# A change to a kernel

A Trainium2 kernel in raw Bass. Each change is traced through the code before it is run; then its result is given, and at the end why.

## The inputs

From the reference program:

~~~python
D_MODEL = 1024
BATCH = 1
SEQ = 512
DEPTH = 2
GRID_W = 64
CTX_LEN = 256
N_MIXERS = 2
RMS_EPS = 1e-6
RW_HEAD = 64
RW_WIDTH = D_MODEL
RW_HEADS = RW_WIDTH // RW_HEAD
W_LORA = 64
A_LORA = 64
RW_IN_COLS = 4 * RW_WIDTH + 2 * (W_LORA + A_LORA)
RW_MIX_COLS = 3 * RW_WIDTH + 2 * (W_LORA + A_LORA)
GN_EPS = 64e-5
DA_HEADS = 8
DA_HEAD = 64
DA_VHEAD = 2 * DA_HEAD
DA_QW = DA_HEADS * 2 * DA_HEAD
DA_VW = DA_HEADS * DA_VHEAD
DA_GW = DA_VW
DA_IN_COLS = 2 * DA_QW + DA_VW + DA_GW
SUBLN_EPS = 1e-5
ROPE_THETA = 10000.0
ROPE_FREQS = DA_HEAD // 4
Q_BLOCK = 128
N_A = (DEPTH + 1) // 2
N_B = DEPTH // 2
EPS = 1e-6
N_MOD = 9
GROUP_W = 256
MIX_W = 4 * GROUP_W
FNET_HEADS = 4
FNET_HD = GROUP_W // FNET_HEADS
MLA_HEADS = 4
QK_NOPE = 64
QK_ROPE = 32
AXIS_ROPE = QK_ROPE // 2
V_HD = 64
Q_RANK = 192
KV_RANK = 128
ROPE_BASE = 10000.0
SGU_HEADS = 4
SGU_HD = GROUP_W // SGU_HEADS
SGU_CHUNK = 128
POOL_WINDOWS = (2, 4, 8, 16)
POOL_GROUPS = len(POOL_WINDOWS)
D_FF = 2816
OFF_F = 0
def setup_inputs(seed=0):
    out = dict(first_inputs(seed))
    for name, value in second_inputs(seed + 1).items():
        if name != "x":
            out[name + "_2"] = value
    return out
def setup_inputs(seed=0):
    import zlib
    import numpy as np
    out = dict(_drawn_inputs(seed))
    spreads = {}
    factors = {'norm_g': 6.042,
     'rw_w2': 44.588,
     'rw_a0': 7.036,
     'rw_a2': 7.198,
     'rw_gn_g': 64.0,
     'rw_gn_b': 64.0,
     'da_qn': 42.377,
     'da_kn': 49.826,
     'da_lam': 8.0,
     'da_subln': 177.336,
     'ctx_2': 64.0,
     'c_ctx_2': 20.191,
     'g_ffn1_2': 21.368,
     'g_q_2': 200.0,
     'w_uq_2': 10.314,
     'g_kv_2': 200.0,
     'g_sgu_2': 29.208,
     'b_sgu_2': 200.0,
     's_pool_2': 22.52,
     'g_ffn2_2': 22.216,
     'rw_kk': 6.877,
     'b_ada_2': 8.0,
     'w13_ffn1_2': 4.157,
     'w2_ffn1_2': 4.194,
     'g_mix_2': 6.58,
     'w_in_2': 2.972,
     'w_fnet_2': 23.799,
     'w_ukv_2': 3.398,
     'w_sgu_2': 8.0,
     'w_pool_2': 8.0,
     'w_out_2': 2.939,
     'w13_ffn2_2': 4.161,
     'w2_ffn2_2': 4.17}
    for name, (base, spread) in spreads.items():
        noise = np.random.default_rng([zlib.crc32(name.encode()), seed]).standard_normal(out[name].shape)
        drawn = base * np.exp(spread * noise) if base else spread * noise
        out[name] = jnp.asarray(drawn.astype(out[name].dtype))
    for name, factor in factors.items():
        out[name] = (out[name] * factor).astype(out[name].dtype)
    return out
~~~

## The kernel

This version passes the check below. Parts that the changes do not touch are left out, as marked.

~~~python
import math
from contextlib import ExitStack
import concourse.bass as bass
import numpy as np
from concourse import mybir
from concourse.alu_op_type import AluOpType as ALU
F32 = mybir.dt.float32
F32R = mybir.dt.float32r
ACT = mybir.ActivationFunctionType
AX = mybir.AxisListType.X
P = 128
D = 1024
# ... lines 13 to 16 left out
NB = T // P
CH = 64
NCH = T // CH
HD = 64
# ... lines 21 to 30 left out
LATC = LAT // CH
ORDER = (
# ... lines 33 to 35 left out
def constant_tables():
    t = {}
    row, col = np.arange(P)[:, None], np.arange(P)[None, :]
    t["ident"] = (row == col).astype(np.float32)
    t["head_ones"] = (row // HD == col // HD).astype(np.float32)
    t["ones"] = np.ones((P, P), np.float32)
    def rotation(n, half, start=0):
# ... lines 43 to 50 left out
    t["rot_mla"] = rotation(96, 8, HD)
    t["eps"] = np.tile(np.array([1e-6, 1e-5, 64e-5, 1e-12, 0, 0, 0, 0], np.float32), (P, 1))
    return t
def wkv_tables():
    t = {}
    row, col = np.arange(P)[:, None] % CH, np.arange(CH)[None, :]
# ... lines 57 to 66 left out
    t["chunk_reset"] = np.tile((np.arange(T) % CH != 0).astype(np.float32), (P, 1))
    return t
def phase_tables():
# ... lines 70 to 84 left out
    c = np.arange(HD)
    ang = 2 * np.pi * ((c[:, None] * c[None]) % HD) / HD
    z = np.zeros((HD, HD))
    cs = [np.block([[m, z], [z, m]]) for m in (np.cos(ang), np.sin(ang))]
    t["dft_head"] = np.concatenate(cs, 1).astype(np.float32)
    for name, L in (("dft_lat", LAT), ("dft_ctx", CTX)):
        i = np.arange(L)
        a = 2 * np.pi * ((i[:, None] * i[None]) % L) / L
        s = 1.0 / math.sqrt(L * HD)
        both = np.stack([np.cos(a) * s, -np.sin(a) * s], 0).reshape(2, L // P, P, L)
        t[name] = both.transpose(2, 0, 1, 3).reshape(P, -1).astype(np.float32)
    inv_count = np.zeros((P, 2, T), np.float32)
    for g, w in enumerate((2, 4, 8, 16)):
        for c0, L in BOTH:
            i = np.arange(L)
            lo_, hi_ = np.clip(i - w // 2, 0, L), np.clip(i - w // 2 + w, 0, L)
            inv_count[HD * (g % 2):HD * (g % 2) + HD, g // 2, c0:c0 + L] = 1.0 / (hi_ - lo_)
# ... lines 102 to 104 left out
    out, at = {}, 0
# ... lines 106 to 121 left out
SIGNALS = (
# ... lines 123 to 125 left out
    "da_gate_ready", "da_w_ready0", "da_w_ready1", "dve_order", "exps_ready", "g_done", "g_ready", "gate_normed",
# ... lines 127 to 142 left out
    "w_ready0", "w_ready1", "x_ready", "xz_done", "y2_done", "y2_ready", "y_done", "y_ready", "z_done", "z_masked",
)
SHARED = {
# ... lines 146 to 176 left out
    "da_hat_ready": "y_done",
    "da_normed_ready": "y2_done",
# ... lines 179 to 218 left out
        self.name, self.base, self.per = name, 1, 1
    def at(self, i, k):
        return self.per * i + (self.base + k)
# ... lines 222 to 224 left out
    def mark(self, ins, sig=None):
        sig = sig or self.own
        ins.then_inc(sig.h, 1)
        self.count[sig] = self.count.get(sig, 0) + 1
        return sig
    def __call__(self, ins, sig=None):
        sig = self.mark(ins, sig)
        self.eng.wait_ge(sig.h, sig.at(self.i, self.count[sig]))
    def end(self, before={}):
        for sig, n in self.count.items():
# ... lines 235 to 237 left out
    def __init__(self, K, C, at, buf, sum_banks, pair=False):
        self.K, self.C, self.at, self.buf, self.sum_banks, self.pair = K, C, at, [b[:, 0:C] for b in buf], sum_banks, pair
        self.parts = BOTH if C == T else ((0, C // 2), (C // 2, C // 2))
        self.adds = KT - 3 if pair else KT - 2
        sig = K.sig
# ... lines 243 to 279 left out
        at = self.sum_at(p) + t[0]
# ... lines 281 to 291 left out
        mm, PS, ones = self.K.nc.tensor.matmul, self.K.PS, self.K.const("ones")[:, 0:1]
# ... lines 293 to 315 left out
class Kernel:
    def __init__(self, nc, stack, dram):
# ... lines 318 to 329 left out
        self.PS = stack.enter_context(nc.psum_tensor("banks", [P, 8 * PSUM_BANK], F32))
# ... lines 331 to 359 left out
    def sig(self, name, per=1):
        s = self.signals[name]
        s.per = per
        return s
# ... lines 364 to 370 left out
        at, n = self.const_at[name]
        return self.consts[:, at:at + n]
    def par(self, name):
        at, n = PARAM_AT[name]
# ... lines 375 to 378 left out
        out, at = [], 0
# ... lines 380 to 391 left out
        two = lambda k: slice(2 * k, 2 * k + 2)
# ... lines 393 to 406 left out
        bank = lambda b, n=512: PS[:, b * 512:b * 512 + n]
        row_bank, rstd_bank = bank(6, P), 4
        turn_bank = lambda s: bank((3, 7)[s % 2], P)
        mm, tt = nc.tensor.matmul, nc.vector.tensor_tensor
        sig = self.sig
# ... lines 412 to 645 left out
        sig, mm = self.sig, nc.tensor.matmul
# ... lines 647 to 649 left out
        bank = lambda m, c0, n: PS[:, 2 * (m % 4) * 512 + c0:2 * (m % 4) * 512 + c0 + n]
# ... lines 651 to 768 left out
    def ffn(self, layer, which, segs, m, gain, tag, following):
# ... lines 770 to 839 left out
        half = self.small[:, 32:48].rearrange("p (k c) -> p k c", c=2)
        tt, stt, mm = nc.vector.tensor_tensor, nc.vector.scalar_tensor_tensor, nc.tensor.matmul
        bank = lambda b, n=H: PS[:, b * 512:b * 512 + n]
        spans = [(0, C)] if C <= 512 else [(0, H), (H, H)]
        sig = self.sig
# ... lines 845 to 850 left out
        sil_ready, g_ready, ghi, glo = sig("silu_a_ready0"), sig("g_full_ready0"), sig("g_hi_ready0"), sig("g_lo_ready")
# ... lines 852 to 869 left out
        with nc.Block() as block:
# ... lines 871 to 884 left out
            def _(pe):
# ... lines 886 to 895 left out
                def plain_group(u):
                    q = begin["g", u]
                    quads = [(0, A11, A12, 0), (0, A21, A22, 2), (1, A11, A12, 1), (1, A21, A22, 3)]
                    for n in range(4):
                        take_bank(bank_no("g", u, n), *((sil_ready, 2 * u + n + 1) if n < 2 else (g_ready, 2 * u + n - 1)))
# ... lines 901 to 978 left out
            def _(act):
# ... lines 980 to 993 left out
                def g_high(u):
                    act.wait_ge(g_ready.h, g_ready.at(0, 2 * u + 2))
# ... lines 996 to 1008 left out
                def after(n):
# ... lines 1010 to 1023 left out
                    elif strassen and part == P6:
                        done()
                        act.wait_ge(g_ready.h, g_ready.at(0, 2 * u - 1))
# ... lines 1027 to 1029 left out
                    elif strassen and part == P7:
                        done()
                        act.wait_ge(g_ready.h, g_ready.at(0, 2 * u))
# ... lines 1033 to 1072 left out
            def _(dve):
# ... lines 1074 to 1089 left out
                def gated(u, h, value):
                    g = SG[u % 2][:, h * H:h * H + H]
                    dve.wait_ge(sil_ready.h, sil_ready.at(0, 2 * u + h + 1))
                    tt(g, g, value, ALU.mult).then_inc(g_ready.h, 1)
# ... lines 1094 to 1202 left out
        self.advance(2 * FT, sil_ready, g_ready)
        self.advance(FT, ghi, glo)
        self.advance(6 * KT + 1, out_done)
    def ffn_sevens(self, layer, which, m, gain, tag, following):
# ... lines 1207 to 1286 left out
        half = self.small[:, 32:48].rearrange("p (k c) -> p k c", c=2)
        tt, stt, mm = nc.vector.tensor_tensor, nc.vector.scalar_tensor_tensor, nc.tensor.matmul
        bank = lambda b, n=H: PS[:, b * 512:b * 512 + n]
        sig = self.sig
# ... lines 1291 to 1296 left out
        sil_ready, g_ready, ghi, glo, g_sums = sig("silu_a_ready0"), sig("g_full_ready0"), sig("g_hi_ready0"), sig("g_lo_ready"), sig("g_sums_made")
        banks, released, release, freed = {}, [-1] * 8, [None] * 8, {}
# ... lines 1299 to 1302 left out
        for q, (unit, part) in enumerate(slots):
# ... lines 1304 to 1311 left out
            elif kind == "g" and part == 0 and unit not in sevens:
                for x in range(4):
                    allot((unit, x), q, q + 3, *((sil_ready, 2 * u + x + 1) if x < 2 else (g_ready, 2 * u + x - 1)))
# ... lines 1315 to 1333 left out
        with nc.Block() as block:
# ... lines 1335 to 1456 left out
            def _(act):
# ... lines 1458 to 1475 left out
                def g_high(u):
                    act.wait_ge(g_ready.h, g_ready.at(0, 2 * u + 2))
# ... lines 1478 to 1508 left out
                def after(n):
# ... lines 1510 to 1523 left out
                    elif unit in sevens and kind == "g" and part == P6:
                        done()
                        act.wait_ge(g_ready.h, g_ready.at(0, 2 * u - 1))
# ... lines 1527 to 1530 left out
                    elif unit in sevens and kind == "g" and part == P7:
                        done()
                        act.wait_ge(g_ready.h, g_ready.at(0, 2 * u))
# ... lines 1534 to 1580 left out
            def _(dve):
# ... lines 1582 to 1602 left out
                def gated(u, h, value):
                    g = SG[u % RAW][:, h * H:h * H + H]
                    dve.wait_ge(sil_ready.h, sil_ready.at(0, 2 * u + h + 1))
                    tt(g, g, value, ALU.mult).then_inc(g_ready.h, 1)
# ... lines 1607 to 1751 left out
        self.advance(2 * FT, sil_ready, g_ready)
# ... lines 1753 to 1781 left out
        some, more, lo, h0, h1, wlo = self.overlay("rwkv", [
            ("rw_x_hi", 6 * T, y), ("rw_x_hi2", 2 * T, land), ("rw_x_lo", KT * T, 0), ("rw_w_hi0", KT * P, land + 2 * T),
            ("rw_w_hi1", KT * P, land + 2 * T + KT * P), ("rw_w_lo", 4096, KT * T)])
# ... lines 1785 to 1789 left out
    def rwkv(self):
# ... lines 1791 to 1793 left out
        mask_kb, mask_bb = self.const("mask_kb"), self.const("mask_bb").rearrange("p (x n) -> p x n", n=CH)
        levels = self.const("levels").rearrange("p (l n) -> p l n", n=2 * CH)
        two = lambda ap: ap.rearrange("p (d n) -> p d n", d=2)
        chunks = lambda ap: ap.rearrange("p (c n) -> p c n", n=CH)
# ... lines 1798 to 1816 left out
        with_own, without = (E2[:, 0, :, 1:65], E2[:, 1, :, 0:64]), (E2[:, 0, :, 0:64], E2[:, 1, :, 1:65])
# ... lines 1818 to 1821 left out
        MK = [t.rearrange("p (b h d w n) -> p b h d w n", b=3, h=2, d=2, w=2) for t in (MK0, MK1)]
        XR = [t.rearrange("p (b d w h n) -> p b d w h n", b=3, d=2, w=2, h=2) for t in (XR0, XR1)]
        As = [t.rearrange("p (h b d n) -> p h b d n", h=2, b=3, d=2) for t in (As0, As1)]
        GK = [t.rearrange("p (b d h x n) -> p b d h x n", b=3, d=2, h=2, x=2) for t in (GK0, GK1)]
# ... lines 1826 to 1828 left out
        Vt = [t.rearrange("p (b h n) -> p b h n", b=3, h=2) for t in (Vt0, Vt1)]
        EPc = [self.small[:, 400 + 24 * s:424 + 24 * s].rearrange("p (c b d) -> p c b d", c=2, d=2) for s in range(2)]
        kstd, krec, ostd, orec = (self.small[:, 448 + 12 * s:460 + 12 * s] for s in range(4))
        more = self.small[:, 64:64 + 56].rearrange("p (i n) -> p i n", n=7)
        pair = self.par("pair").rearrange("p (i n) -> p i n", n=12)
        bank = lambda b, n=512: PS[:, b * 512:b * 512 + n]
        banks2 = lambda b: PS[:, b * 512:b * 512 + 1024].rearrange("p (h n) -> p h n", n=512)
        half = lambda x: slice(HD * x, HD * x + HD)
        tok = lambda ch: slice(ch * CH, ch * CH + CH)
        bds = [(b, d) for b in range(3) for d in range(2)]
        tiles = [(x, y) for x in range(2) for y in range(2)]
        sig = self.sig
        w_ready, lw_ready, pads, more_ready = [sig(n, 16) for n in ("pair_w_ready", "pair_w_ready_r", "pair_w_ready_v", "pair_w_ready_g")], sig("lora_w_ready", 16), sig("pads_zeroed"), sig("pair_params_ready")
        proj_done, u_copied, gate_ready = sig("proj_done", 4), sig("u_copied", 3), sig("gate_silu_ready")
        lora_done, rates_ready, fac_ready = sig("lora_done", 4), sig("rates_ready", 4), sig("rate_gains_ready", 2)
        ls_ready, exp_ready = sig("log_decay_ready", 2), sig("exps_ready", 4)
        k_ready, r_ready, v_ready = sig("k_ready"), sig("r_ready"), sig("v_ready")
        ksq_ready, kss_done, kstd_ready = sig("k_square_ready"), sig("k_sum_done"), sig("k_norm_ready")
        krec_ready, kbc_done, kkn_ready = sig("k_rstd_ready"), sig("k_rstd_broadcast", 2), sig("k_normed")
        bsq_ready, bsum_done, streams, bon_ready = sig("bonus_ready"), sig("bonus_sum_done"), sig("streams_ready"), sig("bonus_taken")
        am_done, am_masked = sig("am_done", 24), sig("am_masked", 6)
        as_done, as_ready = sig("as_done", 8), sig("as_ready", 2)
        mk_copied, mk_masked = sig("mk_copied", 6), sig("mk_masked", 6)
        x_ready, z_done, z_masked, xz_done = sig("x_ready", 12), sig("z_done", 40), sig("z_masked", 10), sig("xz_done", 40)
# ... lines 1853 to 1860 stand in the diff
        oscan_done, o_ready, osum_done = sig("o_scan_done", 2), sig("o_ready"), sig("o_sum_done")
        o_centred, osq_ready, ovar_done, ostd_ready = sig("o_centred"), sig("o_square_ready"), sig("o_var_done"), sig("o_std_ready")
        orec_ready, obc_done, o_scaled = sig("o_rstd_ready"), sig("o_rstd_broadcast", 2), sig("o_scaled")
        pair_done = sig("pair_done")
        shifted_in, tanh_ready = sig("lora_shifted"), sig("lora_tanh_ready")
        ada_ready, ada_rest = [sig(f"ada_w_ready{s}", 16) for s in range(4)], sig("ada_w_rest", 16)
        rows_done, rows_copied, turned, cols_taken = sig("ada_row_done0", 4), sig("ada_row_copied0"), sig("ada_transposed0"), sig("ada_columns_taken")
        ada_added, back = sig("ada_tile_out0"), sig("residual_loaded", 64)
        w_hi, w_lo, y_stashed, y_back = sig("rw_w_hi", 4), sig("rw_w_lo", 4), sig("y_stashed", 16), sig("y_back", 16)
        ADA = 8
        HK = KT // 2
        in_k = lambda t: t.rearrange("p (k n) -> p k n", n=512)
        ada_at = [in_k(t) for t in (self.HN[:, 0:4096], self.mixer_span(4096, 8192), W_[:, 2048:4096], rest[:, 2048:6144])]
        ada_late = in_k(rest[:, 0:2048])
        ada_tile = lambda n: self.dram["ada_w0"][4 + n] if n < 2 else self.dram["ada_w1"][n - 2]
        ada_w = lambda n, kt: ada_at[n % 4][:, kt] if n % 4 != 2 or kt < HK else ada_late[:, kt - HK]
# ... lines 1877 to 1883 left out
        mm, tt, stt = nc.tensor.matmul, nc.vector.tensor_tensor, nc.vector.scalar_tensor_tensor
# ... lines 1885 to 1889 left out
        with nc.Block() as block:
# ... lines 1891 to 1933 left out
            def _(pool):
# ... lines 1935 to 1938 left out
                for i in range(PAIRS):
                    for j in range(3):
                        for e in range(2):
                            raw = MK[e][:, j].rearrange("p h d w n -> p h (d w n)")
                            pool.wait_ge(mk_copied.h, mk_copied.at(i, 2 * j + e + 1))
                            nc.gpsimd.tensor_tensor(raw, raw, mask_kb.unsqueeze(1).broadcast_to([P, 2, 256]), ALU.mult).then_inc(mk_masked.h, 1)
                    for e in range(2):
                        pool.wait_ge(mk_masked.h, mk_masked.at(i, 5 + e))
                        both = MK[e][:, :, :, 0, 1], MK[e][:, :, :, 1, 1]
                        nc.gpsimd.tensor_tensor(both[0], both[0], both[1], ALU.add).then_inc(mk_summed.h, 1)
            @block.tensor
            def _(pe):
# ... lines 1951 to 1963 left out
                def lora(i, w):
                    for c0, n in BOTH:
                        for d in range(2):
                            b = lora_bank(i, 2 * w + d)
                            ins = mm(PS[:, b * 512 + c0:b * 512 + c0 + n], W2[HD * d:HD * d + HD, w * P:w * P + P],
                                     LW[HD * d:HD * d + HD, w, c0:c0 + n], start=True, stop=True)
# ... lines 1970 to 1978 left out
                def head_stats(b, src, done):
                    for n in range(NB):
                        ins = mm(bank(b)[:, 2 * n:2 * n + 2], src[:, n * P:n * P + P], blk[:, 0:P:HD], start=True, stop=True)
                    ins.then_inc(done.h, 1)
                    yield 1.3
                def broadcast(b, stat, done):
                    for n in range(NB):
                        for h in range(2):
                            ins = mm(PS[half(h), b * 512 + n * P:b * 512 + n * P + P], stat[:, 2 * n + h:2 * n + h + 1].broadcast_to([P, HD]),
# ... lines 1988 to 2080 left out
                def first_products(i, e, j):
                    for q in range(4):
                        d, src, ba, col = q % 2, (kb, bb)[q // 2], 4 * e + 2 * (q // 2), 128 * (q % 2)
                        for h, c in tiles:
                            t = tok(2 * (3 * e + j) + c)
                            ins = mm(bank(ba + h)[half(c), col:col + 2 * CH].rearrange("p (w n) -> p w n", w=2),
# ... lines 2087 to 2089 left out
                def inverse_seed(i, e):
                    for n, (b, d) in enumerate(bds):
                        for h, c in tiles:
                            t = tok(2 * (3 * e + b) + c)
                            ins = mm(bank(4 * e + 2 + h)[half(c), n * CH:n * CH + CH], Kt[half(h), d, t], bb[half(h), d, t],
# ... lines 2095 to 2097 left out
                def level_z(i, e):
                    for n, (b, d) in enumerate(bds):
                        for c, h in tiles:
                            ins = mm(bank(4 * e + c)[half(h), n * CH:n * CH + CH], As[e][half(c), h, b, d], XR[e][half(c), b, d, 0, h],
# ... lines 2102 to 2104 left out
                def level_t(i, e):
                    for n, (b, d) in enumerate(bds):
                        ins = nc.tensor.transpose(bank(4 * e + 2, 768)[:, n * P:n * P + P],
                                                  XR[e][:, b, d, 0].rearrange("p h n -> p (h n)"), ident)
                    ins.then_inc(t_done.h, 1)
                def level_xz(i, e):
                    for n, (b, d) in enumerate(bds):
                        for h, c in tiles:
                            ins = mm(bank(4 * e + h)[half(c), n * CH:n * CH + CH], Ts[e][half(h), b, d, c], Zs[e][half(h), c, b, d],
                                     start=True, stop=True)
                            if n == 5:
                                ins.then_inc(xz_done.h, 1)
                def time_major(i, e, b):
                    sl = slice((3 * e + b) * P, (3 * e + b + 1) * P)
                    for n, src in enumerate((Kt[:, 0, sl], Kt[:, 1, sl], v[:, sl])):
                        ins = nc.tensor.transpose(bank(4 * e + 2)[:, n * P:n * P + P], src, ident)
                    ins.then_inc(tr_done.h, 1)
                def time_major_hats(i, e, bs, bnk):
                    for m, b in enumerate(bs):
                        sl = slice((3 * e + b) * P, (3 * e + b + 1) * P)
                        for n, src in enumerate((kb[:, 0, sl], kb[:, 1, sl], bb[:, 0, sl], bb[:, 1, sl])):
                            ins = nc.tensor.transpose(bank(bnk + m)[:, n * P:n * P + P], src, ident)
                    ins.then_inc(hat_done.h, 1)
# ... lines 2128 to 2134 stand in the diff
                def y_products(i, e, bs, done):
                    ns = [(b, d, h) for b in bs for d in range(2) for h in range(2)]
# ... lines 2137 to 2143 stand in the diff
                def transitions(i, e):
                    for n, (b, d) in enumerate(bds):
                        for c, h in tiles:
                            mm(bank(4 * e + c)[half(h), n * CH:n * CH + CH], GK[e][half(c), b, d, h, 1], kbb[e][half(c), b, 2 + d, h],
                               start=True, stop=True)
                        for c, h in tiles:
                            mm(bank(4 * e + 2 + c)[half(h), n * CH:n * CH + CH], kbb[e][half(c), b, d, h], Vt[e][half(c), b, h],
                               start=True, stop=False)
                        for c, h in tiles:
                            ins = mm(bank(4 * e + 2 + c)[half(h), n * CH:n * CH + CH], kbb[e][half(c), b, 2 + d, h],
                                     GK[e][half(c), b, d, h, 0], start=False, stop=True)
                            if n == 5:
                                ins.then_inc(mn_done.h, 1)
                def outputs(i):
                    for e in range(2):
# ... lines 2159 to 2162 left out
                        for b in range(3):
                            for c, h in tiles:
                                mm(bank(2 + c)[half(h), b * CH:b * CH + CH], Vt[e][half(c), b, h], MK[e][half(c), b, h, 0, 1],
                                   start=True, stop=False)
                            for d in range(2):
                                for c, h in tiles:
                                    ins = mm(bank(2 + c)[half(h), b * CH:b * CH + CH], GK[e][half(c), b, d, h, 0], XR[e][half(c), b, d, 1, h],
# ... lines 2170 to 2173 left out
                        for n, (b, d) in enumerate(bds):
                            for c, h in tiles:
                                ins = mm(bank(4 + c)[half(h), n * CH:n * CH + CH], GK[e][half(c), b, d, h, 1], XR[e][half(c), b, d, 1, h],
# ... lines 2177 to 2180 left out
                def blocks_of(i):
# ... lines 2182 to 2184 left out
                        for e in range(2):
                            if j:
                                pe.wait_ge(am_masked.h, am_masked.at(i, 2 * (j - 1) + e + 1))
                                pe.wait_ge(mk_copied.h, mk_copied.at(i, 2 * (j - 1) + e + 1))
                            elif e:
                                pe.wait_ge(bon_ready.h, bon_ready.at(i, 1))
                            first_products(i, e, j)
                    for e in range(2):
                        pe.wait_ge(am_masked.h, am_masked.at(i, 4 + e + 1))
                        inverse_seed(i, e)
                    for l in range(5):
                        for e in range(2):
                            if l == 0:
                                pe.wait_ge(as_ready.h, as_ready.at(i, e + 1))
                            pe.wait_ge(x_ready.h, x_ready.at(i, 2 * l + e + 1))
                            level_z(i, e)
# ... lines 2201 to 2207 stand in the diff
                            pe.wait_ge(t_ready.h, t_ready.at(i, 2 * l + e + 1))
                            level_xz(i, e)
                            if l <= 2:
                                time_major(i, e, l)
                            if l == 3:
                                pe.wait_ge(mk_masked.h, mk_masked.at(i, 5 + e))
                                g_products(i, e)
                            if l == 4:
                                time_major_hats(i, e, (0, 1), 4 * e + 2)
                    for e in range(2):
                        pe.wait_ge(x_ready.h, x_ready.at(i, 10 + e + 1))
                        y_products(i, e, (0, 1), y_done)
                    for e in range(2):
                        pe.wait_ge(hat_ready.h, hat_ready.at(i, e + 1))
# ... lines 2222 to 2229 stand in the diff
                    pe.wait_ge(block_ready.h, block_ready.at(i, 1))
                    owed = -sum(next(fill) for _ in range(3))
                    pe.wait_ge(block_ready.h, block_ready.at(i, 2))
                    for n, (s, d) in enumerate(steps):
                        if n >= 2:
                            pe.wait_ge(state_ready.h, state_ready.at(i, n - 1))
                        to, before = ORDER[d][s], ORDER[d][s - 1]
                        for h in range(2):
                            mm(bank(d)[half(h), 0:CH], Mst[half(h), to % 2, to // 2, d], Nall[half(h), before % 2, before // 2, d],
                               start=True, stop=True).then_inc(scan_done.h, 1)
                        owed += 1.3 if i + 1 < PAIRS else 0.8
                        while d and owed > 0:
                            owed -= next(fill, 3)
                    pe.wait_ge(state_ready.h, state_ready.at(i, 22))
                    for c in range(NCH):
                        ds_ = [d for d in range(2) if ORDER[d][0] != c]
                        for d in ds_:
                            before = ORDER[d][ORDER[d].index(c) - 1]
                            for h in range(2):
                                ins = mm(PS[half(h), CH * c:CH * c + CH], Nall[half(h), before % 2, before // 2, d], Rt[half(h), d, tok(c)],
# ... lines 2250 to 2275 left out
            def _(act):
# ... lines 2277 to 2295 left out
                def deviations(gn):
                    act.wait_ge(ovar_done.h, ovar_done.at(gn, 1))
                    nc.scalar.activation(ostd, bank(2, 12), ACT.Sqrt, bias=eps[:, 2:3], scale=1.0 / HD).then_inc(ostd_ready.h, 1)
# ... lines 2299 to 2330 left out
                def blocks_of(i):
                    for j in range(3):
                        for e in range(2):
                            act.wait_ge(am_done.h, am_done.at(i, 4 * (2 * j + e) + 4))
                            nc.scalar.copy(MK[e][:, j].rearrange("p h d w n -> p h (d w n)"), banks2(4 * e)[:, :, 0:256]).then_inc(mk_copied.h, 1)
                    for e in range(2):
                        act.wait_ge(as_done.h, as_done.at(i, 4 * e + 4))
                        nc.scalar.copy(As[e].rearrange("p h b d n -> p h (b d n)"), banks2(4 * e + 2)[:, :, 0:384]).then_inc(as_ready.h, 1)
                    for l in range(5):
                        for e in range(2):
                            act.wait_ge(t_done.h, t_done.at(i, 2 * l + e + 1))
                            nc.scalar.copy(Ts[e].rearrange("p b d c n -> p (b d c n)"), bank(4 * e + 2, 768)).then_inc(t_ready.h, 1)
                        for e in range(2):
                            if l <= 2:
                                act.wait_ge(tr_done.h, tr_done.at(i, 2 * l + e + 1))
                                nc.scalar.copy(GK[e][:, l, :, :, 1].rearrange("p d h n -> p (d h) n"),
                                               bank(4 * e + 2, 2 * P).rearrange("p (x n) -> p x n", n=HD))
# ... lines 2348 to 2355 stand in the diff
                        src, dst = banks2(bnk) if n == 2 else bank(bnk).unsqueeze(1), kbb[e][:, b:b + n]
                        act.wait_ge(hat_done.h, hat_done.at(i, m))
                        act.wait_ge(xz_done.h, xz_done.at(i, 32 + 4 * e + 4))
                        nc.scalar.copy(dst[:, :, 0:2].rearrange("p b x h n -> p b (x h n)"), src[:, :, 0:2 * P])
                        nc.scalar.mul(dst[:, :, 2:4].rearrange("p b x h n -> p b (x h n)"), src[:, :, 2 * P:4 * P], -1.0).then_inc(hat_ready.h, 1)
                    for e in range(2):
# ... lines 2362 to 2368 stand in the diff
                        if i > 1:
                            act.wait_ge(y_stashed.h, y_stashed.at(i - 2, 16))
                        nc.scalar.copy(Y[i][:, 3 * e * P:3 * (e + 1) * P].rearrange("p (b c n) -> p c b n", c=2, n=CH),
                                       banks2(2)[:, :, 0:192].rearrange("p c (b n) -> p c b n", n=CH)).then_inc(o_copied.h, 1)
                act.wait_ge(pads.h, pads.at(0, 1))
                act.wait_ge(more_ready.h, more_ready.at(0, 1))
                act.wait_ge(shifted_in.h, shifted_in.at(0, 1))
                nc.scalar.activation(LW[:, 0, :], LW[:, 0, :], ACT.Tanh).then_inc(tanh_ready.h, 1)
                streams_of(0, None)
                for i in range(PAIRS):
                    blocks_of(i)
                    if i + 1 < PAIRS:
                        streams_of(i + 1, i - 1 if i else None)
                centred_squares(PAIRS - 2)
                take_rows(0)
# ... lines 2384 to 2396 left out
            def _(dve):
# ... lines 2398 to 2418 left out
                def centre(gn, L):
                    dve.wait_ge(osum_done.h, osum_done.at(gn, 1))
                    L(stt(Y[gn], bank(2, T), -1.0 / HD, Y[gn], ALU.mult, ALU.add), o_centred)
# ... lines 2422 to 2432 left out
                def receptance_terms(i, e, L):
                    dve.wait_ge(o_done.h, o_done.at(i, 8 * e + 8))
                    for c in range(2):
                        Rc = Rt[:, :, 3 * e * P:3 * (e + 1) * P].rearrange("p d (b c n) -> p c b d n", c=2, n=CH)[:, c]
                        L.mark(tt(Rc, Rc, banks2(4)[:, c, 0:384].rearrange("p (b d n) -> p b d n", b=3, d=2), ALU.add),
# ... lines 2438 to 2524 left out
                def blocks_of(i, L):
                    heads = lambda m: m.unsqueeze(1).broadcast_to([P, 2, *m.shape[1:]])
                    for j in range(3):
                        for e in range(2):
                            dve.wait_ge(am_done.h, am_done.at(i, 4 * (2 * j + e) + 4))
                            src = banks2(4 * e + 2)
                            L(tt(XR[e][:, j].rearrange("p d w h n -> p h (d w) n"), src[:, :, 0:256].rearrange("p h (x n) -> p h x n", n=CH),
                                 heads(mask_bb), ALU.mult), am_masked)
                            if j == 2:
                                X_ = XR[e].rearrange("p b d w h n -> p (b d) w h n")[:, :, 0]
                                L.mark(tt(X_, X_, eye.unsqueeze(1).unsqueeze(1).broadcast_to([P, 6, 2, CH]), ALU.add), x_ready)
                    for l in range(5):
                        for e in range(2):
                            dve.wait_ge(z_done.h, z_done.at(i, 4 * (2 * l + e) + 4))
                            L.mark(tt(Zs[e].rearrange("p c b d n -> p c b (d n)"), banks2(4 * e)[:, :, 0:384].rearrange("p c (b n) -> p c b n", b=3),
                                      levels[:, l].unsqueeze(1).unsqueeze(1).broadcast_to([P, 2, 3, 2 * CH]), ALU.mult), z_masked)
                            if i + 1 < PAIRS and (l, e) in ((2, 0), (3, 0), (4, 0), (4, 1)):
                                remainder(i + 1, (K_, R_)[l // 4], (l - 2) % 2 if l < 4 else e, L)
                        for e in range(2):
# ... lines 2544 to 2549 stand in the diff
                    for e in range(2):
                        dve.wait_ge(mn_done.h, mn_done.at(i, 4 * e + 4))
                        part = lambda t: t[:, :, 3 * e:3 * e + 3].rearrange("p c b d n -> p c (b d) n")
                        of = lambda b: banks2(b)[:, :, 0:384].rearrange("p c (x n) -> p c x n", n=CH)
                        L.mark(tt(part(Mst), of(4 * e), eye.unsqueeze(1).unsqueeze(1).broadcast_to([P, 2, 6, CH]), ALU.add))
                        ep = EPc[i % 2][:, :, 3 * e:3 * e + 3].rearrange("p c b d -> p c (b d)").unsqueeze(3).broadcast_to([P, 2, 6, CH])
                        L.mark(tt(part(Nall), of(4 * e + 2), ep, ALU.mult), block_ready)
                def scan_of(i, fill, L):
                    due = next(fill)
                    for n, (s, d) in enumerate(steps):
                        dve.wait_ge(scan_done.h, scan_done.at(i, 2 * n + 2))
                        c, b = ORDER[d][s] % 2, ORDER[d][s] // 2
                        L.mark(stt(Nall[:, c, b, d], bank(d)[:, 0:CH], EPc[i % 2][:, c, b, d:d + 1], Nall[:, c, b, d], ALU.mult, ALU.add), state_ready)
                        while due <= n:
                            due = next(fill, 99)
                    dve.wait_ge(o_copied.h, o_copied.at(i, 2))
                    dve.wait_ge(oscan_done.h, oscan_done.at(i, 2))
                    L(tt(Y[i], Y[i], bank(0, T), ALU.add), o_ready)
# ... lines 2568 to 2594 left out
        self.advance(PAIRS, w_hi, w_lo, *w_ready, lw_ready, proj_done, u_copied, gate_ready, lora_done, rates_ready, fac_ready, ls_ready,
                     exp_ready, k_ready, r_ready, v_ready, ksq_ready, kss_done, kstd_ready, krec_ready, kbc_done, kkn_ready,
                     bsq_ready, bsum_done, streams, bon_ready, am_done, am_masked, mk_copied, mk_masked, as_done, as_ready, x_ready, z_done, z_masked, xz_done,
                     t_done, t_ready, tr_done, tm_ready, hat_done, hat_ready, g_done, g_ready, y_done, y_ready, y2_done,
                     y2_ready, mn_done, block_ready, o_done, o_copied, rt_ready, mk_summed, scan_done, state_ready, oscan_done, o_ready,
                     osum_done, o_centred, osq_ready, ovar_done, ostd_ready, orec_ready, obc_done, o_scaled, pair_done)
    def diff_attention(self, gain, shift, scale_by):
# ... lines 2602 to 2606 left out
        scale = HD ** -0.5
# ... lines 2608 to 2620 left out
        AT = AT.rearrange("p (s t n) -> p s t n", s=2, n=P)
# ... lines 2622 to 2637 left out
        bank = lambda b, n=512: PS[:, b * 512:b * 512 + n]
# ... lines 2639 to 2645 left out
        half = lambda c: slice(HD * c, HD * c + HD)
        mm, tt, stt = nc.tensor.matmul, nc.vector.tensor_tensor, nc.vector.scalar_tensor_tensor
        sig = self.sig
# ... lines 2649 to 2682 left out
        at, n_rope = self.phase_at["rope_da"]
        with nc.Block() as block:
            @block.sync
            def _(sp):
# ... lines 2687 to 2692 left out
                def ada_weights(n):
                    to, loaded, _ = ada_home(n)
# ... lines 2695 to 2698 left out
                    sp.dma_start(to, self.dram[f"ada2_w{n // 18}"][n % 18]).then_inc(loaded.h, 16)
# ... lines 2700 to 2724 left out
            def _(pe):
# ... lines 2726 to 2760 left out
                def stats(i):
                    pe.wait_ge(q_copied.h, q_copied.at(i, 1))
                    for n, s in enumerate([sq[0][:, t * P:t * P + P] for t in range(QT)] + [sq[1][:, t * P:t * P + P] for t in range(NB)]):
                        ins = mm(bank(7 if i else 0)[:, 2 * n:2 * n + 2], s, blk[:, 0:P:HD], start=True, stop=True)
# ... lines 2765 to 2858 left out
                def ada_rows(n, before=None, to=ada_bank):
# ... lines 2860 to 2863 left out
                    for kt in range(KT):
                        for g in range(4):
                            ins = mm(to[32 * g:32 * g + 32, :], sil[:, kt, :], w[:, kt, g * P:g * P + P], start=kt == 0, stop=kt == KT - 1)
                            if kt == KT - 1:
                                ins.then_inc(rows_done.h, 1)
                def ada_turn(n, to=ada_bank):
                    pe.wait_ge(rows_copied.h, rows_copied.at(n, 1))
                    nc.tensor.transpose(to, rows[:, n % 2], ident).then_inc(turned.h, 1)
# ... lines 2872 to 2900 left out
                for i in range(HEADS):
# ... lines 2902 to 2915 left out
                    if last:
                        ada_rows(extra[1], to=bank(6, P))
# ... lines 2918 to 2923 left out
                    if last:
                        ada_rows(extra[2], to=bank(6, P))
# ... lines 2926 to 2943 left out
            def _(act):
# ... lines 2945 to 2961 left out
                def deviations(i):
                    act.wait_ge(stat_done.h, stat_done.at(i, 1))
                    nc.scalar.activation(std, bank(7 if i else 0, 20), ACT.Sqrt, bias=eps[:, 0:1], scale=1.0 / HD).then_inc(std_ready.h, 1)
                def widen(i):
                    act.wait_ge(rec_ready.h, rec_ready.at(i, 1))
                    nc.scalar.copy(sq[1].rearrange("p (c n) -> p c n", n=HD), rec[:, 8:20].unsqueeze(2).broadcast_to([P, 2 * NB, HD])).then_inc(k_wide.h, 1)
# ... lines 2968 to 3103 left out
            def _(dve):
# ... lines 3105 to 3169 left out
                l4 = lamv.rearrange("p (a b n) -> p a b n", a=2, n=HD)
                prod = lprod.rearrange("p (a n) -> p a n", n=HD)
# ... lines 3172 to 3245 left out
        total, slots, at, done, due = sum(p[2] for p in parts), [], 0, 0.0, 0.0
# ... lines 3247 to 3257 left out
    def mixing(self, layer, last, gain, shift, scale, gate, following):
# ... lines 3259 to 3290 left out
        Z, QH, KH, Pr, AT, Vt, ZC = self.carve(self.arena, [12 * T, 4 * T, 4 * T, 2 * T, 2 * T, NB * 256, NB * 512])
        Z, QH, KH, Pr, AT = (t.rearrange("p (k n) -> p k n", n=T) for t in (Z, QH, KH, Pr, AT))
        Vt, VT = Vt.rearrange("p (t n) -> p t n", n=256), ZC[:, 0:NB * 256].rearrange("p (t j n) -> p t j n", j=2, n=P)
        ZC = ZC.rearrange("p (t j w n) -> p t j w n", j=2, w=2, n=P)
# ... lines 3295 to 3305 left out
        bank = lambda b, n=512: PS[:, b * 512:b * 512 + n]
        half = lambda c: slice(HD * c, HD * c + HD)
        qs = lambda qt: slice(qt * P, qt * P + P)
        mm, tt, stt = nc.tensor.matmul, nc.vector.tensor_tensor, nc.vector.scalar_tensor_tensor
# ... lines 3310 to 3325 left out
        sig = self.sig
# ... lines 3327 to 3349 left out
        with nc.Block() as block:
# ... lines 3351 to 3411 left out
            def _(pe):
# ... lines 3413 to 3509 left out
                def values(p):
# ... lines 3511 to 3516 left out
                    for t in range(t0, t1):
                        for c in range(2):
                            ins = mm(bank(4, P)[half(c)], Vt[:, t, half(2 * hp + c)], AT[:, c, t * P:t * P + P], start=t == t0, stop=t == t1 - 1)
# ... lines 3520 to 3585 left out
            def _(act):
# ... lines 3587 to 3596 left out
                def take(n):
# ... lines 3598 to 3604 left out
                    if kind == "vsum":
                        ins = nc.scalar.activation(SV[:, j, c0:c0 + size], bank(b, size), ACT.Sqrt, bias=eps[:, 0:1], scale=1.0 / HD)
# ... lines 3607 to 3652 left out
                for t in range(NB):
                    act.wait_ge(v_done.h, v_done.at(0, t + 1))
                    nc.scalar.copy(Vt[:, t], bank(4 + t % 2, 256)).then_inc(v_out.h, 1)
# ... lines 3656 to 3887 left out
def packed(i):
# ... lines 3889 to 3915 left out
        two = w2[:, 20:22].transpose(0, 2, 3, 1, 4).reshape(DEPTH, 1, P, 2048)
# ... lines 3917 to 3924 left out
    for src, dst in ((a["w_fnet_2"], fn), (a["w_pool_2"], pool)):
        for h in range(4):
            s = slice(HD * (h % 2), HD * (h % 2) + HD)
# ... lines 3928 to 3930 left out
    ukv = a["w_ukv_2"].reshape(DEPTH, P, 4, 2, HD).transpose(0, 1, 3, 2, 4).reshape(DEPTH, P, 512)
    sgu = a["w_sgu_2"].transpose(0, 3, 1, 2).reshape(DEPTH, P, 512)
    bsg = np.repeat(a["b_sgu_2"].reshape(DEPTH, 2, 2, 1, P), HD, 3).reshape(DEPTH, 2, P, P)
# ... lines 3934 to 3970 left out
~~~

## The check

Each version is built for the chip and then run in the instruction-level simulator with its race detector on. The run must end, and the outputs must be finite and agree with the reference within bounds. A version can fail by a data race, a semaphore race, a deadlock, NaN or inf, wrong values, a read of memory that it has not written, or a refusal by the build. The simulator fills memory that was never written with NaN and refuses most reads of bytes that still belong to an earlier tile. The race detector takes semaphore waits and drains, with what follows from them, as order. Queue order serves between TensorE's matmuls and transposes, except in the row-tile case below; on another engine it does not order a compute instruction's write after an earlier compute instruction's read, whatever the distance. It also counts as data races, when nothing orders them, two engines on one PSUM bank and 32-partition quadrant, reads included; two matmuls from different row tiles of one tiling mode into one bank and quadrant; and two Pool instructions in which different Q7 cores both read or both write the same 16 partitions, the cores being counted from each operand's start partition. A wait on an engine's compute instruction covers its earlier compute instructions. Most reads of SBUF or PSUM bytes last written under another tensor's name are refused, padding included.

## Change 1, to the kernel above

~~~diff
--- before.py
+++ after.py
@@ -1853,8 +1853,8 @@
         t_done, t_ready = sig("t_done", 10), sig("t_ready", 10)
         tr_done, tm_ready = sig("tr_done", 6), sig("tm_ready", 6)
         hat_done, hat_ready = sig("hat_done", 4), sig("hat_ready", 4)
-        g_done, g_ready = sig("g_done", 4), sig("g_ready", 2)
-        y_done, y_ready, y2_done, y2_ready = sig("y_done", 4), sig("y_ready", 2), sig("y2_done", 4), sig("y2_ready", 2)
+        g_done, g_ready = sig("g_done", 4), sig("g_ready", 6)
+        y_done, y_ready, y2_done, y2_ready = sig("y_done", 4), sig("y_ready", 4), sig("y2_done", 4), sig("y2_ready", 4)
         mn_done, block_ready = sig("mn_done", 8), sig("block_ready", 2)
         o_done, o_copied, rt_ready, mk_summed = sig("o_done", 16), sig("o_copied", 2), sig("rt_ready", 2), sig("mk_summed", 2)
         scan_done, state_ready = sig("scan_done", 44), sig("state_ready", 22)
@@ -2128,7 +2128,7 @@
                 def g_products(i, e):
                     for n, (b, d, h) in enumerate((b, d, h) for b, d in bds for h in range(2)):
                         for c in range(2):
-                            ins = mm(bank(4 * e + 2, 768)[half(c), n * CH:n * CH + CH], MK[e][half(c), b, h, d, 0], Vt[e][half(c), b, h],
+                            ins = mm(bank(4 * e + 2 + h)[half(c ^ h), n // 2 * CH:n // 2 * CH + CH], MK[e][half(c), b, h, d, 0], Vt[e][half(c), b, h],
                                      start=True, stop=True)
                             if n == 11:
                                 ins.then_inc(g_done.h, 1)
@@ -2137,7 +2137,8 @@
                     for b, d, h in ns:
                         n = 4 * b + 2 * d + h
                         for c in range(2):
-                            ins = mm(bank(4 * e, 1536)[half(c), n * P:n * P + P], XR[e][half(c), b, d, 0, h],
+                            o = bank(4 * e + h)[half(c ^ h), (2 * b + d) * P:(2 * b + d) * P + P] if b < 2 else bank(4 * e, 1536)[half(c), n * P:n * P + P]
+                            ins = mm(o, XR[e][half(c), b, d, 0, h],
                                      GK[e][half(c), b, d, h].rearrange("p x n -> p (x n)"), start=True, stop=True)
                             if (b, d, h) == ns[-1]:
                                 ins.then_inc(done.h, 1)
@@ -2201,7 +2202,7 @@
                             if 1 <= l <= 3:
                                 pe.wait_ge(tm_ready.h, tm_ready.at(i, 2 * (l - 1) + e + 1))
                             if l == 4:
-                                pe.wait_ge(g_ready.h, g_ready.at(i, e + 1))
+                                pe.wait_ge(g_ready.h, g_ready.at(i, 3 * e + 3))
                             level_t(i, e)
                         for e in range(2):
                             pe.wait_ge(z_masked.h, z_masked.at(i, 2 * l + e + 1))
@@ -2222,8 +2223,8 @@
                         y_products(i, e, (2,), y2_done)
                         time_major_hats(i, e, (2,), 4 * e + 3)
                     for e in range(2):
-                        pe.wait_ge(y_ready.h, y_ready.at(i, e + 1))
-                        pe.wait_ge(y2_ready.h, y2_ready.at(i, e + 1))
+                        pe.wait_ge(y_ready.h, y_ready.at(i, 2 * e + 2))
+                        pe.wait_ge(y2_ready.h, y2_ready.at(i, 2 + e + 1))
                         pe.wait_ge(hat_ready.h, hat_ready.at(i, 2 + e + 1))
                         transitions(i, e)
                 def scan_of(i, fill):
@@ -2348,8 +2349,11 @@
                                 nc.scalar.copy(Vt[e][:, l].rearrange("p h n -> p (h n)"), bank(4 * e + 2)[:, 2 * P:3 * P]).then_inc(tm_ready.h, 1)
                             if l == 3:
                                 act.wait_ge(g_done.h, g_done.at(i, 2 * e + 2))
-                                nc.scalar.copy(GK[e][:, :, :, :, 0].rearrange("p b d h n -> p (b d h) n"),
-                                               bank(4 * e + 2, 768).rearrange("p (x n) -> p x n", n=HD)).then_inc(g_ready.h, 1)
+                                to = GK[e][:, :, :, :, 0].rearrange("p b d h n -> p (b d) h n")
+                                g = banks2(4 * e + 2)[:, :, 0:384].rearrange("p h (x n) -> p h x n", n=HD)
+                                nc.scalar.copy(to[:, :, 0], g[:, 0]).then_inc(g_ready.h, 1)
+                                for c in range(2):
+                                    nc.scalar.copy(to[half(c), :, 1], g[half(1 - c), 1]).then_inc(g_ready.h, 1)
                         if i + 1 < PAIRS and l in (1, 2):
                             head(i + 1, (K_, R_)[l - 1])
                     def take_hats(e, b, n, bnk, m):
@@ -2362,7 +2366,9 @@
                         take_hats(e, 0, 2, 4 * e + 2, e + 1)
                     for e in range(2):
                         act.wait_ge(y_done.h, y_done.at(i, 2 * e + 2))
-                        nc.scalar.copy(GK[e][:, 0:2].rearrange("p b d h x n -> p (b d h x n)"), bank(4 * e, 1024)).then_inc(y_ready.h, 1)
+                        to = GK[e][:, 0:2].rearrange("p b d h x n -> p (b d) h (x n)")
+                        nc.scalar.copy(to[:, :, 0], bank(4 * e).rearrange("p (x n) -> p x n", n=P)).then_inc(y_ready.h, 1)
+                        nc.scalar.copy(to[half(0), :, 1], bank(4 * e + 1)[half(1)].rearrange("p (x n) -> p x n", n=P)).then_inc(y_ready.h, 1)
                         take_hats(e, 2, 1, 4 * e + 3, 2 + e + 1)
                     for e in range(2):
                         act.wait_ge(o_done.h, o_done.at(i, 8 * e + 4))
@@ -2544,6 +2550,10 @@
                             dve.wait_ge(xz_done.h, xz_done.at(i, 4 * (2 * l + e) + 4))
                             X_ = XR[e].rearrange("p b d w h n -> p h (b d) w n")[:, :, :, 0]
                             L.mark(tt(X_, X_, banks2(4 * e)[:, :, 0:384].rearrange("p h (x n) -> p h x n", n=CH), ALU.subtract), x_ready)
+                    for e in range(2):
+                        dve.wait_ge(y_done.h, y_done.at(i, 2 * e + 2))
+                        to = GK[e][:, 0:2].rearrange("p b d h x n -> p (b d) h (x n)")
+                        L.mark(nc.vector.tensor_copy(to[half(1), :, 1], bank(4 * e + 1)[half(0)].rearrange("p (x n) -> p x n", n=P)), y2_ready)
                     for e in range(2):
                         dve.wait_ge(y2_done.h, y2_done.at(i, 2 * e + 2))
                         L.mark(nc.vector.tensor_copy(GK[e][:, 2].rearrange("p d h x n -> p (d h x n)"), bank(4 * e + 2)), y2_ready)
~~~

### Trace

1. The hunks, in order.
 - 1: `g_ready` goes from 2 to 6 per pair; `y_ready` and `y2_ready` from 2 to 4.
 - 2: `g_products` writes `bank(4 * e + 2 + h)[half(c ^ h), n // 2 * CH...]` instead of a 768-column run on `half(c)`.
 - 3: `y_products`, for `b < 2`, writes `bank(4 * e + h)[half(c ^ h), (2 * b + d) * P...]`; `b == 2` keeps its place.
 - 4: the PE wait on `g_ready` at l = 4 becomes `3 * e + 3`.
 - 5: the PE waits before `transitions` become `y_ready` 2e+2 and `y2_ready` 2+e+1.
 - 6: one ACT copy of g becomes three, two of them crossing halves.
 - 7: one ACT copy of y becomes two: all of bank 4e, and the upper half of bank 4e+1.
 - 8: DVE gains one copy per e, from the lower half of bank 4e+1, marked on `y2_ready`.

2. Index check for `g_products`. The enumeration has h fastest, so n = 2·(2b+d)+h and n // 2 is the bd index 0..5. Columns run 0..383 in each of banks 4e+2 and 4e+3, inside 512. At n = 0 (h = 0), c = 0 lands in half 0 and c = 1 in half 1. At n = 1 (h = 1), c = 0 lands in half 1 and c = 1 in half 0. At n = 11, bd = 5, columns 320..383. No two (bd, h, c) share a place.

3. Do two row tiles meet in one bank and quadrant? The operands start at `half(c)`, so c is the row tile. With h fixed the bank is fixed, and c ^ h is one-to-one in c, so each half of each bank is written by one row tile only. All four row/column tile pairs are used, as `level_z` already uses them (`half(c)` in, `half(h)` out). The earlier writers there are the l = 3 `level_t` transposes, whose ACT read is behind `pe.wait_ge(t_ready.h, ...)` before `level_xz` and `g_products`. Closed.

4. Completion of g. Increments sit only on n == 11: h = 1, c = 0 and c = 1. The h = 0 tiles carry none, while other four-tile products increment four times. Can n = 10 be unfinished when ACT sees 2e+2? Row tile 0 is covered by the c = 0 increment and row tile 64 by the c = 1 increment, and both are needed to reach the count. The Trainium skill's TensorE page says concurrent matmuls complete in program order and that one increment on the last tile is sound; the check also lets a wait on an engine's compute instruction cover its earlier compute instructions. `y_products` has the same form: `ns[-1]` is (1,1,1), two increments per e, `y_done` 2 then 4. Closed.

5. ACT copies of g. `to` is `[P, 6, 2, 64]`: in GK the b stride is 512 and the d stride 256, so (b d) merges. `g` is `[P, 2, 6, 64]`. `to[:, :, 0]` and `g[:, 0]` are both `[128, 6, 64]`. For h = 1, `to[half(c), :, 1]` takes `g[half(1 - c), 1]`, and the product of c was written to half(c ^ 1) = half(1 - c). Values match, and every byte of the x = 0 part of GK is filled. Operands start at partitions 0 or 64, fp32 PSUM to SBUF, which ScalarE may do; the dim 0 step stays one row. The names `to`, `g` and `c` are local and no printed later line of that function relies on an older binding.

6. Counts of `g_ready`. Each pair gives 3 for e = 0 and 3 for e = 1, in ACT order. PE waits for 3 before `level_t(i, 0)` at l = 4 and 6 before `level_t(i, 1)`, so all reads of banks 4e+2 and 4e+3 end before the rewrite. per = 6 matches `at(i, ...)`. On the last pair the count reaches 6 again, and `self.advance` still lists the signal. The body of `advance` is not printed. The waiter shown is the only printed one in `rwkv`; the other `g_ready` variables name `g_full_ready0`.

7. Index check for `y_products`. For b < 2, 2b+d is 0..3, columns 0..511 of bank 4e or 4e+1, and a 128-column output stays in one bank. For b = 2, n = 8..11 gives columns 1024..1535 of the span, bank 4e+2, as DVE's later `bank(4 * e + 2)` expects. Row tiles in bank 4e+1: row 0 to the upper half, row 64 to the lower. The previous writer, `level_xz`, used row tile h for both halves of bank 4e+h; does that meet the new writes? PE waits `x_ready` 10+e+1, which follows DVE's read after `xz_done`. Closed by that wait.

8. Values of y. ACT copies bank 4e with partition = c for h = 0, shape `[128, 4, 128]` on both sides. For h = 1, c = 0 is in half 1 and goes to `to[half(0), :, 1]` on ACT; c = 1 is in half 0 and goes to `to[half(1), :, 1]` on DVE. Columns (2b+d)·128 match the (b d) index, and (x n) is 128 wide. All of `GK[e][:, 0:2]` is rewritten.

9. PSUM conflict between ACT and DVE. After `y_done` both may run on bank 4e+1 at once. ACT reads `half(1)`, quadrants 2 and 3; DVE reads `half(0)`, quadrants 0 and 1. The PSUM page reports different quadrants of one bank clean. ACT's other read is bank 4e, which DVE does not touch in this stage. Meanwhile PE writes banks 4e+2 and 4e+3, or the other e's four banks. Closed.

10. SBUF hazards on GK. The DVE write takes partitions 64..127, h = 1, b < 2; the ACT writes take the rest of b < 2; `y_products` for b = 2 reads only `GK[e][..., 2, ...]`. The reads of b < 2 by PE end at `y_done` 2e+2, which both writers wait for. Earlier ACT writes of those bytes reach DVE through `tm_ready` and `g_ready`, PE, then `y_done`. In the next pair ACT rewrites GK behind `tr_done`, issued by PE after it waited for `y2_ready`. Ordered.

11. Counts before `transitions`. ACT gives `y_ready` 2 for e = 0 and 4 for e = 1; PE waits 2e+2. DVE marks `y2_ready` 1 and 2 in the new loop, 3 and 4 in the old loop. PE waits 3 for e = 0 and 4 for e = 1. Value 3 means both new copies and the e = 0 b = 2 copy are complete, since one FIFO engine makes all the increments. So, with the unchanged wait on `hat_ready` 2+e+1, `bank(4 * e + c)` and `bank(4 * e + 2 + c)` are free. The mark tallies reach 4 per pair, equal to per. The body of `end` is left out; the printed `at` gives consistent targets.

12. Could the longer DVE sequence deadlock? DVE waits `y_done` 2 and 4 before `y2_done`. PE issues both (0, 1) products after `x_ready` 11 and 12, already made by DVE at l = 4. PE then needs `hat_ready` 1 and 2 from ACT, whose first `take_hats` calls wait only on `hat_done` and `xz_done`, both behind PE. ACT's later `take_hats(e, 2, ...)` needs PE's next products, which do not need DVE's new copies. No cycle.

13. DVE legality. `tensor_copy` has one PSUM input, 64 partitions from 0 to 64, fp32 out to SBUF. The hang rule needs two SBUF inputs and does not arise. The neighbour before it writes XR and the one after writes GK b = 2; no shared bytes.

14. Weighing: no fault follows from the printed lines. The riskiest new access is DVE's read of bank 4e+1 beside ACT's read of the same bank; the disjoint halves close it, with `y2_ready.at(i, 2 + e + 1)` guarding the rewrite. Some doubt stays over shared signals and the unprinted `advance` and `end`. The forecast is a pass.

Verdict before the run: it passes the check (chance of passing: 88 in 100).

### Result

The version passed the check.

## Why change 1 passed

A near version failed with a data race:

~~~text
PsumBankConflict: PSUM bank conflict (core 0): PE WRITE(banks) and the earlier PE WRITE(banks) both use PSUM bank 2, partitions 64-95, and nothing orders them: the earlier instruction is PE instruction #1035 and engine PE is only synchronized with PE instructions through #979. PSUM collision: two Tensor Engine matmuls from different row tiles (stationary operands at SBUF partitions 64 and 0, tiling mode 64x64) write the same PSUM bank quadrant (partitions 64-127 and 64-127) without ordering. The PE array runs different row tiles of one tiling mode concurrently; on trn2 this is NRT error 1004 (PSUM_COLLISION) at 4 or more fp32 columns per matmul and silently wrong sums at 1-2 columns.
[cut]
~~~

From that version to this one (the hunks that bear on the fault; 5 others are left out):

~~~diff
--- before.py
+++ after.py
@@ -2129,5 +2129,5 @@
                     for n, (b, d, h) in enumerate((b, d, h) for b, d in bds for h in range(2)):
                         for c in range(2):
-                            ins = mm(bank(4 * e + 2, 768)[half(c ^ h), n * CH:n * CH + CH], MK[e][half(c), b, h, d, 0], Vt[e][half(c), b, h],
+                            ins = mm(bank(4 * e + 2 + h)[half(c ^ h), n // 2 * CH:n // 2 * CH + CH], MK[e][half(c), b, h, d, 0], Vt[e][half(c), b, h],
                                      start=True, stop=True)
                             if n == 11:
@@ -2138,5 +2138,6 @@
                         n = 4 * b + 2 * d + h
                         for c in range(2):
-                            ins = mm(bank(4 * e, 1536)[half(c ^ h), n * P:n * P + P], XR[e][half(c), b, d, 0, h],
+                            o = bank(4 * e + h)[half(c ^ h), (2 * b + d) * P:(2 * b + d) * P + P] if b < 2 else bank(4 * e, 1536)[half(c), n * P:n * P + P]
+                            ins = mm(o, XR[e][half(c), b, d, 0, h],
                                      GK[e][half(c), b, d, h].rearrange("p x n -> p (x n)"), start=True, stop=True)
                             if (b, d, h) == ns[-1]:
~~~

The place most easily broken is the split of the output by head. With `half(c ^ h)` both row tiles c = 0 and c = 1 write each partition half, one for h = 0 and the other for h = 1. With no wait between those matmuls, that is safe only if the two heads stand in different banks. `bank(4 * e + 2 + h)` in `g_products` and `bank(4 * e + h)` in `y_products` for `b < 2` ensure it: within one bank h is fixed, so each half has one row tile. The product for b = 2 keeps `half(c)`, where the row tile equals the output half.

The near version had `half(c ^ h)` but kept `bank(4 * e + 2, 768)` and `bank(4 * e, 1536)`, with n interleaving the heads. In `g_products`, n = 0, c = 1 and n = 1, c = 0 then both wrote partitions 64-127 of bank 4e+2, from row tiles 64 and 0. The message reports that for bank 2, with stationary operands at partitions 64 and 0. The printed part of it names no source line; the `g_products` pair at e = 0 is the likely one. The rule is in the message and in the Trainium skill's PSUM page: different row tiles of one tiling mode may not write one bank and quadrant at once, and queue order does not help. The passing kernel before the change was protected by `half(c)`.

On a chip. No chip run of this version is shown, and a pass in the simulator leaves that open.

The trace in hindsight. The forecast was right. Steps 3 and 7 decided it: fixed h fixes the bank, and c ^ h then gives each half one row tile. Step 9's quadrant split between ACT and DVE and step 11's `y2_ready` targets of 3 and 4 recount correctly. The pass settles, for the simulator, the doubt about the unprinted `advance` and `end` bodies that steps 6 and 11 left open. The waits that step 10 names for the ordering into the next pair are printed; only the lines where PE calls its `blocks_of` are not.

To carry over. When a change moves matmul outputs to other partition halves, list for each PSUM bank and quadrant the start partitions of the stationary operands that write it; two different row tiles of one tiling mode there need separate banks or quadrants, or a wait or an explicit drain between them.
